# A change to a kernel

A Trainium2 kernel in raw Bass. Each change is traced through the code before it is run; then its result is given, and at the end why.

## The inputs

From the reference program:

~~~python
D_MODEL = 1024
BATCH = 1
SEQ = 512
DEPTH = 1
N_HEADS_NSA = 8
HEAD_DIM = 64
N_KV_GROUPS = 2
HPG = N_HEADS_NSA // N_KV_GROUPS
CMP_BLOCK = 32
CMP_STRIDE = 16
CMP_HIDDEN = 128
SEL_BLOCK = 64
N_SELECT = 16
WINDOW = 512
Q_BLOCK = 128
NSA_W = N_HEADS_NSA * HEAD_DIM
GMLP_WIDTH = 512
GMLP_GROUPS = 4
GMLP_CHUNK = 128
GMLP_GROUP_DIM = GMLP_WIDTH // GMLP_GROUPS
MEM_TOKENS = 256
MEM_HEADS = 4
MEM_HEAD_DIM = 128
MEM_W = MEM_HEADS * MEM_HEAD_DIM
D_FF = -(-8 * D_MODEL // (3 * 256)) * 256
KV_W = 2 * N_KV_GROUPS * HEAD_DIM
GATE_W = 3 * N_HEADS_NSA
IN_W = NSA_W + 3 * KV_W + 2 * GMLP_WIDTH + GATE_W
SPLITS = [NSA_W, NSA_W + KV_W, NSA_W + 2 * KV_W, NSA_W + 3 * KV_W, NSA_W + 3 * KV_W + 2 * GMLP_WIDTH]
EPS = 1e-6
NEG = -1e30
FORCE_SCORE = 1e6
kernel_name = "nsa_gmlp_griffin_gated_hybrid"
_drawn_inputs = setup_inputs
def setup_inputs(seed: int = 0) -> dict:
    key = jax.random.key(seed)
    ks = iter(jax.random.split(key, 40))
    L = DEPTH
    def w(shape, fan_in):
        return jax.random.normal(next(ks), shape, jnp.float32) * fan_in ** -0.5
    def gain(shape):
        return 1.0 + 0.02 * jax.random.normal(next(ks), shape, jnp.float32)
    def small(shape, s):
        return s * jax.random.normal(next(ks), shape, jnp.float32)
    return {
        "x": jax.random.normal(next(ks), (BATCH, SEQ, D_MODEL), jnp.float32),
        "mem": jax.random.normal(next(ks), (BATCH, MEM_TOKENS, D_MODEL), jnp.float32),
        "norm_mix": gain((L, D_MODEL)),
        "w_in": w((L, D_MODEL, IN_W), D_MODEL),
        "w_cmp_k1": w((L, CMP_BLOCK * HEAD_DIM, CMP_HIDDEN), CMP_BLOCK * HEAD_DIM),
        "w_cmp_k2": w((L, CMP_HIDDEN, HEAD_DIM), CMP_HIDDEN),
        "w_cmp_v1": w((L, CMP_BLOCK * HEAD_DIM, CMP_HIDDEN), CMP_BLOCK * HEAD_DIM),
        "w_cmp_v2": w((L, CMP_HIDDEN, HEAD_DIM), CMP_HIDDEN),
        "pe_cmp_k": small((L, CMP_BLOCK, HEAD_DIM), 0.1),
        "pe_cmp_v": small((L, CMP_BLOCK, HEAD_DIM), 0.1),
        "ln_sgu": gain((L, GMLP_WIDTH)),
        "w_spatial": w((L, GMLP_GROUPS, GMLP_CHUNK, GMLP_CHUNK), GMLP_CHUNK),
        "b_spatial": 1.0 + small((L, GMLP_GROUPS, GMLP_CHUNK), 0.1),
        "w_proj_a": w((L, NSA_W, D_MODEL), NSA_W),
        "w_proj_b": w((L, GMLP_WIDTH, D_MODEL), GMLP_WIDTH),
        "w_merge": w((L, D_MODEL, 2 * D_MODEL), D_MODEL),
        "b_merge": small((L, 2 * D_MODEL), 0.1),
        "w_out": w((L, D_MODEL, D_MODEL), D_MODEL),
        "norm_mem_q": gain((L, D_MODEL)),
        "norm_mem_kv": gain((L, D_MODEL)),
        "w_mq": w((L, D_MODEL, MEM_W), D_MODEL),
        "w_mkv": w((L, D_MODEL, 2 * MEM_W), D_MODEL),
        "w_mo": w((L, MEM_W, D_MODEL), MEM_W),
        "norm_ffn": gain((L, D_MODEL)),
        "w_gate_up": w((L, D_MODEL, 2 * D_FF), D_MODEL),
        "w_down": w((L, D_FF, D_MODEL), D_FF),
        "norm_final": gain((D_MODEL,)),
    }
def setup_inputs(seed=0):
    import zlib
    import numpy as np
    out = dict(_drawn_inputs(seed))
    spreads = {}
    factors = {'norm_mix': 4.487,
     'pe_cmp_k': 8.0,
     'pe_cmp_v': 3.872,
     'ln_sgu': 8.0,
     'b_merge': 3.118,
     'norm_mem_q': 8.0,
     'norm_mem_kv': 8.0,
     'norm_ffn': 12.814,
     'norm_final': 7.881}
    for name, (base, spread) in spreads.items():
        noise = np.random.default_rng([zlib.crc32(name.encode()), seed]).standard_normal(out[name].shape)
        drawn = base * np.exp(spread * noise) if base else spread * noise
        out[name] = __import__('jax').numpy.asarray(drawn.astype(out[name].dtype))
    for name, factor in factors.items():
        out[name] = (out[name] * factor).astype(out[name].dtype)
    return out
~~~

## The kernel

This version passes the check below. Parts that the changes do not touch are left out, as marked.

~~~python
from contextlib import ExitStack
import numpy as np
P = 128
T = 512
D = 1024
KT = D // P
TB = T // P
HD = 64
PAIRS = 4
NCMP = 31
CJ = 16
MEM = 256
MB = MEM // P
MH = 4
# ... lines 15 to 66 stand in the diff
def unit_off(qb):
    return P * qb * (qb + 1) // 2
def row_off(kb):
# ... lines 70 to 73 left out
class Steps:
    def __init__(self):
        self.base, self.k, self.turn = 0, 0, None
    def add(self):
# ... lines 78 to 86 left out
def build(nc, wpk, xT, memT, w1d, cst, bsp, out):
# ... lines 88 to 90 left out
    ALU, ACT, AX = mybir.AluOpType, mybir.ActivationFunctionType, mybir.AxisListType.X
    with ExitStack() as ctx:
# ... lines 93 to 95 left out
        def at(name, off, shape, dt=F32):
            n = int(np.prod(shape[1:]))
            assert off + n <= total, (name, off + n)
            return nc.alloc_sbuf_tensor_at(name, shape, dt, offset=base + 4 * off)
        def sem(name):
            return ctx.enter_context(nc.semaphore(name))
# ... lines 102 to 107 left out
        XH = at("x_hi", o, [P, KT, T], F32R)
        OUTT = at("out_t", o, [P, KT, T])
        o += KT * T
        XL = at("x_lo", o, [P, KT, T], F32R)
        o += KT * T
        CST = at("cst", o, [P, NCOL])
        o += NCOL
        ONES = at("ones", o, [P, P]); o += P
        RS = at("rs", o, [P, T]); o += T
        RSM = at("rs_mem", o, [P, MEM]); o += MEM
        ACC = at("acc", o, [P, T]); o += T
        SQ = at("sq", o, [P, 2, T]); o += 2 * T
        Z = at("z", o, [P, 4, T]); o += 4 * T
# ... lines 121 to 134 left out
        H = at("h", z0, [P, KT, T])
        U = at("u", z0, [P, 4, T])
        VT = at("v_tok", z0 + 2048, [P, TB, T])
        MK = at("mk", z0 + 4096, [P, MH, MEM])
        MV = at("mv", z0 + 5120, [P, MB, MH * P])
# ... lines 140 to 157 left out
        HZ = at("hz", z + 17216, [P, 2, 4 * NCMP])
        PP = at("pp", z + 13632, [P, 2, 1280])
        PT = at("pt", z + 16192, [P, 2, 1280])
# ... lines 161 to 170 stand in the diff
        MXL = at("mix_lo", z + 16384, [P, KT, T], F32R)
        HQ = at("hq", z + 20480, [P, 2, T])
        HH = at("hid_hi", z, [P, FT, T], F32R)
        HL = at("hid_lo", z + FT * T, [P, FT, T], F32R)
        def cc(name, a=0, b=None):
            c, w = COL[name]
            return CST[:, c + a:c + (w if b is None else b)]
        IDENT = cc("ident")
        LB = [ctx.enter_context(nc.psum_tensor(f"lin{i}", [P, T], F32)) for i in range(2)]
        SB = [ctx.enter_context(nc.psum_tensor(f"score{i}", [P, T], F32)) for i in range(3)]
        RB = [ctx.enter_context(nc.psum_tensor(f"turn{i}", [P, T], F32)) for i in range(2)]
        OB = ctx.enter_context(nc.psum_tensor("heads", [P, T], F32))
        w_loaded = [sem(f"w_loaded{s}") for s in range(SLOTS)]
        hi_ready = sem("hi_ready")
# ... lines 185 to 194 stand in the diff
        rms_ready = sem("rms_ready")
        panel_half = sem("panel_half")
        panel_free = sem("panel_free")
        s_done, s_free = sem("s_done"), sem("s_free")
        r_done, r_free = sem("r_done"), sem("r_free")
        o_done, o_free = sem("o_done"), sem("o_free")
# ... lines 201 to 211 left out
        mix_ready, mixhi_ready, mixlo_ready = sem("mix_ready"), sem("mixhi_ready"), sem("mixlo_ready")
        act_tanh = sem("act_tanh")
        hid_ready, hidhi_ready, hidlo_ready = sem("hid_ready"), sem("hidhi_ready"), sem("hidlo_ready")
# ... lines 215 to 239 left out
        def _(pool):
            pool.memset(ONES[:, :], 1.0 / D).then_inc(ones_ready, 1)
            pool.memset(PCT[:, :, :], 0.0).then_inc(ones_ready, 1)
            def split(i, s):
                pool.wait_ge(hi_ready, i + 1)
                pool.tensor_tensor(WL[:, s, :, :], WRAW[:, s, :, :], WH[:, s, :, :].bitcast(F32),
                                   ALU.subtract).then_inc(lo_ready, 1)
            with pool.Fori(0, NCHUNK // SLOTS) as g:
                for s in range(SLOTS):
                    split(g * SLOTS + s, s)
            for i in range(NCHUNK // SLOTS * SLOTS, NCHUNK):
# ... lines 251 to 260 stand in the diff
                s = i % SLOTS if s is None else s
                act.wait_ge(w_loaded[s], 16 * (i // SLOTS + 1) if turn is None else turn)
                act.activation(WH[:, s, :, :], WRAW[:, s, :, :], ACT.Copy).then_inc(hi_ready, 1)
# ... lines 264 to 300 stand in the diff
            act.activation(HZ[:, 1, :], HZ[:, 1, :], ACT.Tanh, scale=GC).then_inc(gelu_tanh, 1)
            def turned_values(n, off):
                act.wait_ge(r_done, n + 1)
# ... lines 304 to 307 left out
                ins.then_inc(r_free, 1)
            def keys_hi(off, width):
                act.activation(KH[:, :, off:off + width], KR[:, :, off:off + width], ACT.Copy).then_inc(keyhi_ready, 1)
# ... lines 311 to 327 stand in the diff
                def ahead(k):
                    i = C_ATT + k + 3
                    w_hi(i, i % SLOTS, (i // SLOTS + 1) * 16 + c * 16)
                def exps(u):
                    for qb in range(TB):
                        act.wait_ge(s_free, fil + (2 + 4 * u + qb + 1))
# ... lines 334 to 339 left out
                def turned(u):
                    for f in range(3):
                        k = 2 + 3 * u + f + (2 if u >= 2 else 0)
                        act.wait_ge(r_done, tur + (k + 1))
                        bank = RB[(R_ATT + k) % 2]
# ... lines 345 to 414 left out
            for half in range(2):
                for k in range(4):
                    n = 4 * half + k
                    act.wait_ge(mix_ready, n + 1)
                    act.activation(MXH[:, n, :], Z[:, 2 * (k % 2), :], ACT.Copy, scale=0.5).then_inc(mixhi_ready, 1)
                    w_hi(C_MRG + (4 if half == 0 else 16) + k + 3)
# ... lines 421 to 434 stand in the diff
                                   scale=CST[:, bass.ds(n + COL["gq"][0], 1)]).then_inc(xhi_ready, 1)
# ... lines 436 to 441 stand in the diff
                    if qb % 2 == 0:
                        act.wait_ge(p_max, 2 * n + qb // 2 + 1)
                    j = 4 * (n % 2) + qb
                    bank = SB[(F_CROSS + 2 * n + qb // 2) % 3]
                    ins = act.activation(P2[:, n % 2, qb, :], bank[:, (qb % 2) * MEM:(qb % 2 + 1) * MEM], ACT.Exp,
                                         bias=MN[:, j:j + 1], scale=-1.0, accum_out=DEN[:, j:j + 1])
                    if qb % 2:
# ... lines 449 to 466 stand in the diff
                n = k
                act.wait_ge(h_ready, KT + n + 1)
                act.activation(XH[:, n, :], H[:, n, :], ACT.Copy, scale=cc("gf", n, n + 1)).then_inc(xhi_ready, 1)
                act.wait_ge(acc_ready, 2 * KT + n - 1)
                act.activation(SQ[:, k % 2, :], H[:, n, :], ACT.Square).then_inc(sq_ready, 1)
# ... lines 472 to 474 left out
            with act.Fori(0, FT // 2) as r:
                for k in range(2):
# ... lines 477 to 483 left out
                    act.activation(HH[:, bass.ds(j, 1), :].rearrange("p a n -> p (a n)"), Z[:, 2 * k, :], ACT.Copy,
                                   scale=0.5).then_inc(hidhi_ready, 1)
# ... lines 486 to 494 left out
        def _(dve):
# ... lines 496 to 498 left out
            def x_lo(n, gain, count):
                dve.wait_ge(xhi_ready, count + 1)
                dve.scalar_tensor_tensor(XL[:, n, :], H[:, n, :], gain, XH[:, n, :].bitcast(F32),
                                         ALU.mult, ALU.subtract).then_inc(xlo_ready, 1)
            def add_square(count, first, k2):
                dve.wait_ge(sq_ready, count + 1)
                if first:
                    dve.tensor_copy(ACC[:, :], SQ[:, k2, :]).then_inc(acc_ready, 1)
                else:
                    dve.wait_ge(acc_ready, count)
                    dve.tensor_tensor(ACC[:, :], ACC[:, :], SQ[:, k2, :], ALU.add).then_inc(acc_ready, 1)
            def inverse(n_root, dst):
                dve.wait_ge(rms_ready, n_root)
                dve.reciprocal(dst, dst).then_inc(s_free, 1)
            def times_rms(p, dst, w=T, rs=None, lo=0, hi=P, dlo=None):
# ... lines 514 to 543 stand in the diff
            for s in range(2):
# ... lines 545 to 550 stand in the diff
                        for a in range(2):
                            src = KC[g * HD:(g + 1) * HD, s, :].rearrange(
# ... lines 553 to 557 left out
            def keys_in(p, off):
# ... lines 559 to 563 left out
                ins.then_inc(panel_free, 1)
            def keys_lo(n, off, width):
                dve.wait_ge(keyhi_ready, n)
                dve.tensor_tensor(KL[:, :, off:off + width], KR[:, :, off:off + width],
# ... lines 568 to 575 stand in the diff
            dve.tensor_scalar(HZ[:, 1, :], HZ[:, 1, :], GA, 1.0, ALU.mult, ALU.add).then_inc(dve_step, st.add())
            chain()
            dve.tensor_tensor(HZ[:, 1, :], HZ[:, 1, :], HZ[:, 0, :], ALU.mult).then_inc(gelu_arg, 1)
            dve.wait_ge(gelu_tanh, 1)
            dve.scalar_tensor_tensor(HZ[:, 1, :], HZ[:, 1, :], 1.0, HZ[:, 0, :], ALU.add, ALU.mult).then_inc(gelu_done, 1)
# ... lines 581 to 596 left out
            with dve.Fori(0, PAIRS) as c:
# ... lines 598 to 657 left out
                    dve.tensor_tensor(RC[:, e, :], RC[:, e, :], cc("valid"), ALU.mult).then_inc(dve_step, st.add())
# ... lines 659 to 675 left out
                dve.scalar_tensor_tensor(Z[:, 3, :], Z[:, 3, :], 1.0, Z[:, 2, :], ALU.add, ALU.mult).then_inc(gelu_done, 1)
                dve.wait_ge(chunk_used, C_ATT + 4 + c * 4)
                times_rms(P_ATT + 3, SIG[:, bass.ds(c, 1), :].rearrange("p a n -> p (a n)")).then_inc(panel_free, 1)
                weigh(3)
                dve.wait_ge(onhi_ready, c + 1)
                dve.tensor_tensor(ONL[:, bass.ds(c, 1), :].rearrange("p a n -> p (a n)"), OB[:, :],
# ... lines 682 to 688 stand in the diff
            chain()
            for b in range(TB):
# ... lines 691 to 693 left out
            dve.reciprocal(LS[:, :], LS[:, :]).then_inc(dve_step, st.add())
# ... lines 695 to 737 left out
            def clear_sum():
                dve.memset(ACC[:, :], 0.0).then_inc(dve_step, st.add())
# ... lines 740 to 745 stand in the diff
                    hn = H[:, bass.ds(n, 1), :].rearrange("p a n -> p (a n)")
                    dve.wait_ge(chunk_used, n + (C_OUT + 1))
                    dve.tensor_tensor(hn, hn, LB[(P_OUT + k) % 2][:, :], ALU.add).then_inc(h_ready, 1)
                    dve.wait_ge(h_ready, n + 1)
                    dve.wait_ge(xhi_ready, n + (KT + 1))
                    dve.scalar_tensor_tensor(XL[:, bass.ds(n, 1), :].rearrange("p a n -> p (a n)"), hn,
                                             CST[:, bass.ds(n + COL["gq"][0], 1)],
                                             XH[:, bass.ds(n, 1), :].rearrange("p a n -> p (a n)").bitcast(F32),
                                             ALU.mult, ALU.subtract).then_inc(xlo_ready, 1)
# ... lines 755 to 766 stand in the diff
                    dve.wait_ge(s_done, k + 1)
                    j = 4 * (n % 2) + 2 * f
                    dve.tensor_reduce(MN[:, j:j + 2], SB[k % 3][:, :].rearrange("p (b m) -> p b m", b=2), AX,
                                      ALU.min).then_inc(p_max, 1)
            def cross_weigh(n):
                dve.wait_ge(s_free, F_CROSS + 2 * n + 2)
                j = 4 * (n % 2)
                dve.reciprocal(RD[:, j:j + 4], DEN[:, j:j + 4]).then_inc(dve_step, st.add())
                chain()
                for qb in range(TB):
                    ins = dve.tensor_scalar(P2[:, n % 2, qb, :], P2[:, n % 2, qb, :], RD[:, j + qb:j + qb + 1], None, ALU.mult)
                ins.then_inc(p_ready, 1)
# ... lines 779 to 792 stand in the diff
                if n % 2 == 0:
                    dve.wait_ge(panel_half, KT + n // 2 + 1)
                else:
                    dve.wait_ge(chunk_used, C_MO + n // 2 + 1)
                dve.tensor_tensor(H[:, n, :], H[:, n, :], LB[(P_MO + n) % 2][:, :], ALU.add).then_inc(h_ready, 1)
                dve.wait_ge(xhi_ready, 2 * KT + n + 1)
                dve.scalar_tensor_tensor(XL[:, n, :], H[:, n, :], cc("gf", n, n + 1), XH[:, n, :].bitcast(F32),
                                         ALU.mult, ALU.subtract).then_inc(xlo_ready, 1)
# ... lines 801 to 830 left out
            for n in range(KT):
                dve.scalar_tensor_tensor(OUTT[:, n, :], H[:, n, :], cc("gfin", n, n + 1), RS[:, :],
                                         ALU.mult, ALU.mult).then_inc(out_ready, 1)
        @block.tensor
        def _(pe):
            def bank_free(p):
                q = p - 2
                if q < 0:
# ... lines 839 to 864 stand in the diff
                if s is not None:
                    pe.wait_ge(s, v)
            X = [(k, XH[:, k, :], XL[:, k, :]) for k in range(KT)]
            def s_bank(n, turn=None):
                if n >= 3:
                    pe.wait_ge(s_free, n - 2 if turn is None else turn * F_PAIR + (n - 2))
                return SB[n % 3]
            def r_bank(n, turn=None):
                if n >= 2:
                    pe.wait_ge(r_free, n - 1 if turn is None else turn * R_PAIR + (n - 1))
                return RB[n % 2]
# ... lines 876 to 903 stand in the diff
                for b in range(TB):
                    ins = pe.transpose(bank[:, b * P:(b + 1) * P], Z[:, z, b * P:(b + 1) * P], IDENT)
                ins.then_inc(r_done, 1)
# ... lines 907 to 917 stand in the diff
                        for u in range(CJ):
                            ins = pe.matmul(bank[:, s * 2 * NCMP:(s + 1) * 2 * NCMP], W1[:, s, u, :], G[:, s, u, :],
                                            start=u == 0, stop=u == CJ - 1)
                    ins.then_inc(s_done, 1)
                if j == 4:
                    turn_values(R_SLC, C_IN + 3, 2)
                    pe.wait_ge(gelu_done, 1)
                    bank = s_bank(F_CMP)
# ... lines 926 to 933 left out
            bank = r_bank(R_GATE)
# ... lines 935 to 938 left out
            with pe.Fori(0, PAIRS) as c:
# ... lines 940 to 950 left out
                def scores(u, qb):
                    bank = s_bank(F_ATT + 2 + 4 * u + qb, c)
                    w = (qb + 1) * P
                    query_key(bank[:, 0:w], u // 2, qb, (KS, KW)[u % 2], w).then_inc(s_done, 1)
                def turn(u, f):
                    bank = r_bank(R_ATT + turn_fill(u, f), c)
# ... lines 957 to 977 left out
                for e in range(2):
                    pe.wait_ge(q_ready, c * 2 + (e + 1))
                    bank = s_bank(F_ATT + e, c)
# ... lines 981 to 1020 left out
                for m in range(2):
                    bank = r_bank(R_ATT + 8 + m, c)
# ... lines 1023 to 1042 left out
            for k in range(4):
                x_panel(C_MRG + k, P_MRG + k)
                if k == 1:
                    pe.wait_ge(vn_ready, TB)
                    for g in range(4):
                        bank = s_bank(F_SGU + g)
                        ws, _ = COL["ws"]
# ... lines 1050 to 1056 left out
                two_panels(n)
            for k in range(8):
                x_panel(C_MRG + 8 + k, P_MRG + 12 + k)
# ... lines 1060 to 1071 stand in the diff
                        qb = 2 * f + b
                        ins = pe.matmul(bank[:, b * MEM:(b + 1) * MEM], HQ[:, n % 2, qb * P:(qb + 1) * P], MK[:, n, :],
                                        start=True, stop=True)
                    ins.then_inc(s_done, 1)
# ... lines 1076 to 1122 stand in the diff
                free(P_GU + j)
                panel(C_GU + j, (P_GU + j) % 2, X)
            with pe.Fori(1, FT // 2) as r:
# ... lines 1126 to 1143 stand in the diff
def kernel(**inputs):
    import concourse.bacc as bacc
    from concourse import mybir
# ... lines 1147 to 1155 left out
    mrg, mkv = tiles(f["w_merge"][0]), tiles(f["w_mkv"][0])
    pa, pb = tiles(f["w_proj_a"][0]), tiles(f["w_proj_b"][0])
    wo, mq, mo = tiles(f["w_out"][0]), tiles(f["w_mq"][0]), tiles(f["w_mo"][0])
    gu, dn = tiles(f["w_gate_up"][0]), tiles(f["w_down"][0])
    pack = np.zeros((NCHUNK, P, KT, P), w_in.dtype)
    at = 0
    def put(x, u0=0):
# ... lines 1163 to 1170 stand in the diff
    for c in range(PAIRS):
        put(win[c])
        put(win[10 + c])
        put(win[14 + c])
        put(mrg[c])
    for half in range(2):
# ... lines 1177 to 1179 left out
        for n in range(4 * half, 4 * half + 4):
            put(mrg[KT + n])
        for n in range(4 * half, 4 * half + 4):
            pack[at, :, 0:4] = pa[n]
# ... lines 1184 to 1191 stand in the diff
    for j in range(FT):
        put(gu[j])
        put(gu[FT + j])
# ... lines 1195 to 1198 left out
    cst = np.zeros((P, NCOL), w_in.dtype)
# ... lines 1200 to 1204 left out
    col("gmix", by_tile(f["norm_mix"][0]))
    col("gmem", by_tile(f["norm_mem_kv"][0]))
    col("gq", by_tile(f["norm_mem_q"][0]))
    col("gf", by_tile(f["norm_ffn"][0]))
    col("gfin", by_tile(f["norm_final"]))
    col("bm", by_tile(f["b_merge"][0]))
    col("lng", by_tile(f["ln_sgu"][0]))
# ... lines 1212 to 1245 left out
~~~

## The check

Each version is built for the chip and then run in the instruction-level simulator with its race detector on. The run must end, and the outputs must be finite and agree with the reference within bounds. A version can fail by a data race, a semaphore race, a deadlock, NaN or inf, wrong values, a read of memory that it has not written, or a refusal by the build. The simulator fills memory that was never written with NaN and refuses most reads of bytes that still belong to an earlier tile.

## Change 1, to the kernel above

~~~diff
--- before.py
+++ after.py
@@ -15,52 +15,55 @@
 FT = 2816 // P
 SLOTS = 4
 CW = KT * P
-C_MEM, N_MEM = 0, 8
-C_IN = C_MEM + N_MEM
-N_IN = 7
+C_IN, N_IN = 0, 7
 C_ATT = C_IN + N_IN
 N_ATT = 4 * PAIRS
 C_MRG = C_ATT + N_ATT
 N_MRG = 20
 C_OUT = C_MRG + N_MRG
-C_MQ = C_OUT + KT
-C_MO = C_MQ + MH
+CROSS = ("k0", "k1", "q0", "v0", "q1", "v1", "k2", "q2", "v2", "k3", "q3", "v3")
+C_X = C_OUT + KT
+C_MO = C_X + len(CROSS)
 C_GU = C_MO + KT // 2
 C_DN = C_GU + 2 * FT
 NCHUNK = C_DN + 3 * KT
 P_ATT = C_ATT
 P_MRG = C_MRG
 P_OUT = P_MRG + 28
-P_MQ = P_OUT + KT
-P_MO = P_MQ + MH
+P_X = P_OUT + KT
+P_MO = P_X + len(CROSS)
 P_GU = P_MO + KT
 P_DN = P_GU + 2 * FT
 C_AB = [C_MRG + 4 + n for n in range(4)] + [C_MRG + 16 + n for n in range(4)]
 P_AB = [P_MRG + 4 + 2 * n for n in range(4)] + [P_MRG + 20 + 2 * n for n in range(4)]
-FREE_MQ = P_OUT
-FREE_GU = FREE_MQ + MH
-F_MEMRMS, F_XRMS, F_HID, F_CMP = 0, 1, 2, 3
-F_ATT, F_PAIR = 4, 18
+FREE_X = P_OUT
+FREE_GU = FREE_X + len(CROSS)
+F_XRMS, F_HID, F_CMP = 0, 1, 2
+F_ATT, F_PAIR = 3, 18
 F_SGU = F_ATT + F_PAIR * PAIRS
-F_QRMS = F_SGU + 4
+F_MEMRMS = F_SGU + 4
+F_QRMS = F_MEMRMS + 1
 F_CROSS = F_QRMS + 1
 F_FRMS = F_CROSS + 2 * MH
 F_ORMS = F_FRMS + 1
-R_MEM, R_SLC, R_WIN, R_GATE = 0, 4, 5, 6
-R_ATT, R_PAIR = 7, 16
-R_CROSS = R_ATT + R_PAIR * PAIRS
+R_SLC, R_WIN, R_GATE = 0, 1, 2
+R_ATT, R_PAIR = 3, 16
+R_X = R_ATT + R_PAIR * PAIRS
+R_VT = [R_X + n for n in (0, 5, 6, 9)]
+R_CT = [R_X + n for n in (1, 3, 7, 10)]
 KS, KW, KC_ = 0, T, 2 * T
 KEYW = KC_ + 32
 VS, VW, VC_ = 0, 256, 512
 KVW = VC_ + HD
-_cols = [("gmix", KT), ("gmem", KT), ("gq", KT), ("gf", KT), ("gfin", KT), ("bm", 2 * KT), ("lng", 4),
-         ("slope", 8), ("valid", TB), ("eps", 1), ("eps4", 1), ("w2k", P), ("w2v", HD), ("pe", 64),
+_cols = [("gmix", KT), ("eps", 1), ("eps4", 1), ("gmem", KT), ("gq", KT), ("gf", KT), ("gfin", KT),
+         ("bm", 2 * KT), ("lng", 4), ("slope", 8), ("valid", TB), ("w2k", P), ("w2v", HD), ("pe", 64),
          ("ident", P), ("tri", P), ("tab", 640), ("ws", 4 * P)]
 COL, NCOL = {}, 0
 for _n, _w in _cols:
     COL[_n] = (NCOL, _w)
     NCOL += _w
 NCOL += -NCOL % 8
+FEW = COL["w2k"][0]
 MASKED = 1e32
 SC_MEM = float(P) ** -0.5
 GC, GA = 0.7978845608028654, 0.044715
@@ -161,10 +164,11 @@
         PC = at("pc", z + 18752, [P, 2, TB, 32])
         PCT = at("pct", z + 19008, [P, 2, T])
         DN = at("dn", z + 20032, [P, 2, 640])
-        MRAW = at("mem_raw", z + 8192, [P, KT, MEM])
-        MSQ = at("mem_sq", z + 10240, [P, KT, MEM])
-        MHH = at("mem_hi", z + 13600, [P, KT, MEM], F32R)
-        MHL = at("mem_lo", z + 15648, [P, KT, MEM], F32R)
+        MRAW = at("mem_raw", z + 20480, [P, KT, MEM])
+        MSQ = at("mem_sq", z + 4096, [P, KT, MEM])
+        MSUM = at("mem_sum", z + 6144, [P, MEM])
+        MHH = at("mem_hi", z + 8192, [P, KT, MEM], F32R)
+        MHL = at("mem_lo", z + 10240, [P, KT, MEM], F32R)
         OSH = at("os_hi", z + 8192, [P, 4, T], F32R)
         OSL = at("os_lo", z + 10240, [P, 4, T], F32R)
         MXH = at("mix_hi", z + 12288, [P, KT, T], F32R)
@@ -185,10 +189,12 @@
         lo_ready = sem("lo_ready")
         chunk_used = sem("chunk_used")
         cst_loaded, mem_loaded = sem("cst_loaded"), sem("mem_loaded")
-        x_loaded = [sem("x_loaded0"), sem("x_loaded1")]
+        tables_loaded = sem("tables_loaded")
+        x_loaded = [sem(f"x_loaded{m}") for m in range(KT // 2)]
         w1_loaded, bsp_loaded, h_loaded = sem("w1_loaded"), sem("bsp_loaded"), sem("h_loaded")
         ones_ready = sem("ones_ready")
         memhi_ready, memlo_ready, memsq_ready = sem("memhi_ready"), sem("memlo_ready"), sem("memsq_ready")
+        memsum_ready = sem("memsum_ready")
         xhi_ready, xlo_ready = sem("xhi_ready"), sem("xlo_ready")
         sq_ready, acc_ready = sem("sq_ready"), sem("acc_ready")
         h_ready = sem("h_ready")
@@ -251,10 +257,10 @@
                 split(i, i % SLOTS)
         @block.scalar
         def _(act):
-            act.dma_start(CST[:, :], cst).then_inc(cst_loaded, 16)
-            act.dma_start(MRAW[:, :, :], memT).then_inc(mem_loaded, 16)
-            for m in range(2):
-                act.dma_start(H[:, 4 * m:4 * m + 4, :], xT[:, 4 * m:4 * m + 4, :]).then_inc(x_loaded[m], 16)
+            act.dma_start(CST[:, 0:FEW], cst[:, 0:FEW]).then_inc(cst_loaded, 16)
+            for m in range(KT // 2):
+                act.dma_start(H[:, 2 * m:2 * m + 2, :], xT[:, 2 * m:2 * m + 2, :]).then_inc(x_loaded[m], 16)
+            act.dma_start(CST[:, FEW:NCOL], cst[:, FEW:NCOL]).then_inc(tables_loaded, 16)
             act.dma_start(W1[:, :, :, :], w1d).then_inc(w1_loaded, 16)
             act.dma_start(BB[:, :, :], bsp.partition_broadcast(P)).then_inc(bsp_loaded, 16)
             def w_hi(i, s=None, turn=None):
@@ -264,37 +270,25 @@
             def root(n, width, eps_bank, dst):
                 act.wait_ge(s_done, n + 1)
                 act.activation(dst, eps_bank[:, 0:width], ACT.Sqrt, bias=cc("eps")).then_inc(rms_ready, 1)
-            def x_tile(n, gain, count):
-                act.activation(XH[:, n, :], H[:, n, :], ACT.Copy, scale=gain).then_inc(xhi_ready, 1)
-                if count >= 2:
-                    act.wait_ge(acc_ready, count - 1)
-                act.activation(SQ[:, count % 2, :], H[:, n, :], ACT.Square).then_inc(sq_ready, 1)
+            def square(n):
+                if n >= 2:
+                    act.wait_ge(acc_ready, n - 1)
+                act.activation(SQ[:, n % 2, :], H[:, n, :], ACT.Square).then_inc(sq_ready, 1)
             w_hi(0)
             act.wait_ge(cst_loaded, 16)
-            act.wait_ge(mem_loaded, 16)
-            for k in range(KT):
-                act.activation(MHH[:, k, :], MRAW[:, k, :], ACT.Copy, scale=cc("gmem", k, k + 1)).then_inc(memhi_ready, 1)
-            w_hi(1)
-            act.activation(MSQ[:, :, :], MRAW[:, :, :], ACT.Square).then_inc(memsq_ready, 1)
+            for n in range(KT):
+                act.wait_ge(x_loaded[n // 2], 16)
+                act.activation(XH[:, n, :], H[:, n, :], ACT.Copy, scale=cc("gmix", n, n + 1)).then_inc(xhi_ready, 1)
+                if n == 3:
+                    w_hi(1)
+                if n >= 4:
+                    square(n - 4)
             w_hi(2)
-            root(F_MEMRMS, MEM, SB[F_MEMRMS % 3], RSM[:, :])
-            for i in range(N_MEM):
-                w_hi(i + 3)
-                act.wait_ge(x_loaded[i // 4], 16)
-                x_tile(i, cc("gmix", i, i + 1), i)
-                if i > 4:
-                    n = i - 5
-                    act.wait_ge(r_done, R_MEM + n + 1)
-                    act.activation(MV[:, :, n * P:(n + 1) * P], RB[(R_MEM + n) % 2][:, 0:MEM].rearrange(
-                        "p (b c) -> p b c", b=MB), ACT.Copy).then_inc(r_free, 1)
-            w_hi(11)
-            act.wait_ge(r_done, R_MEM + 4)
-            act.activation(MV[:, :, 3 * P:4 * P], RB[(R_MEM + 3) % 2][:, 0:MEM].rearrange(
-                "p (b c) -> p b c", b=MB), ACT.Copy).then_inc(r_free, 1)
+            for n in range(4, KT):
+                square(n)
             root(F_XRMS, T, SB[F_XRMS % 3], RS[:, :])
-            w_hi(12)
-            w_hi(13)
-            w_hi(14)
+            for i in range(3, 7):
+                w_hi(i)
             act.wait_ge(s_free, F_HID + 1)
             act.activation(HZ[:, 1, :], HZ[:, 0, :], ACT.Square).then_inc(gelu_sq, 1)
             act.wait_ge(gelu_arg, 1)
@@ -311,17 +305,17 @@
             turned_values(R_SLC, VS)
             act.wait_ge(panel_free, C_IN + 3)
             keys_hi(KS, T)
-            w_hi(15)
+            w_hi(7)
             act.wait_ge(panel_free, C_IN + 5)
             keys_hi(KW, T)
             turned_values(R_WIN, VW)
             act.wait_ge(s_free, F_CMP + 1)
             keys_hi(KC_, 32)
-            w_hi(16)
+            w_hi(8)
             act.wait_ge(r_done, R_GATE + 1)
             act.activation(GT[:, :, :], RB[R_GATE % 2][:, 0:TB * 24].rearrange("p (b c) -> p b c", b=TB),
                            ACT.Tanh, scale=0.5).then_inc(r_free, 1)
-            w_hi(17)
+            w_hi(9)
             act.wait_ge(ones_ready, 2)
             with act.Fori(0, PAIRS) as c:
                 pan, fil, tur = P_ATT + c * 4, F_ATT + c * F_PAIR, R_ATT + c * R_PAIR
@@ -421,14 +415,20 @@
                 if half == 0:
                     act.wait_ge(oslo_ready, 4)
                     act.dma_start(H[:, :, :], xT).then_inc(h_loaded, 16)
+                    act.dma_start(MRAW[:, :, :], memT).then_inc(mem_loaded, 16)
                     for k in range(4):
                         gate_tile(k, P_MRG + 12 + k, C_MRG + 8 + k, 4 + k)
                     for k in range(4):
                         gate_tile(4 + k, P_MRG + 16 + k, C_MRG + 12 + k, KT + 4 + k)
+            act.wait_ge(mem_loaded, 16)
+            act.activation(MSQ[:, :, :], MRAW[:, :, :], ACT.Square).then_inc(memsq_ready, 1)
             with act.Fori(0, 2) as r:
                 for k in range(4):
                     n = r * 4 + k
                     act.wait_ge(h_ready, n + 1)
+                    act.activation(MHH[:, bass.ds(n, 1), :].rearrange("p a n -> p (a n)"),
+                                   MRAW[:, bass.ds(n, 1), :].rearrange("p a n -> p (a n)"), ACT.Copy,
+                                   scale=CST[:, bass.ds(n + COL["gmem"][0], 1)]).then_inc(memhi_ready, 1)
                     act.wait_ge(acc_ready, n + (KT - 1))
                     hn = H[:, bass.ds(n, 1), :].rearrange("p a n -> p (a n)")
                     act.activation(XH[:, bass.ds(n, 1), :].rearrange("p a n -> p (a n)"), hn, ACT.Copy,
@@ -436,6 +436,8 @@
                     act.activation(SQ[:, k % 2, :], hn, ACT.Square).then_inc(sq_ready, 1)
                     i = C_OUT + 3 + k
                     w_hi(i, i % SLOTS, r * 16 + (i // SLOTS + 1) * 16)
+            root(F_MEMRMS, MEM, SB[F_MEMRMS % 3], RSM[:, :])
+            w_hi(C_X + 3)
             root(F_QRMS, T, SB[F_QRMS % 3], RS[:, :])
             def cross_exp(n):
                 for qb in range(TB):
@@ -449,18 +451,41 @@
                         ins.then_inc(s_free, 1)
             def cross_turned(n):
                 for b in range(MB):
-                    k = R_CROSS + 2 * n + b
+                    k = R_CT[n] + b
                     act.wait_ge(r_done, k + 1)
                     act.activation(PT2[:, n % 2, b, :], RB[k % 2][:, :], ACT.Copy).then_inc(r_free, 1)
             def cross_o(n):
                 act.wait_ge(o_done, PAIRS + n + 1)
                 act.activation(OXH[:, n, :], OB[:, :], ACT.Copy).then_inc(onhi_ready, 1)
-            for n in range(MH):
-                cross_exp(n)
-                w_hi(C_MQ + n + 3)
-                if n:
-                    cross_turned(n - 1)
-                    cross_o(n - 1)
+            def memory_values(n):
+                act.wait_ge(r_done, R_VT[n] + 1)
+                act.activation(MV[:, :, n * P:(n + 1) * P], RB[R_VT[n] % 2][:, 0:MEM].rearrange(
+                    "p (b c) -> p b c", b=MB), ACT.Copy).then_inc(r_free, 1)
+            w_hi(C_X + 4)
+            w_hi(C_X + 5)
+            cross_exp(0)
+            w_hi(C_X + 6)
+            memory_values(0)
+            w_hi(C_X + 7)
+            cross_exp(1)
+            cross_turned(0)
+            w_hi(C_X + 8)
+            w_hi(C_X + 9)
+            cross_o(0)
+            cross_turned(1)
+            w_hi(C_X + 10)
+            memory_values(1)
+            cross_exp(2)
+            cross_o(1)
+            w_hi(C_X + 11)
+            w_hi(C_MO)
+            memory_values(2)
+            cross_turned(2)
+            w_hi(C_MO + 1)
+            cross_exp(3)
+            cross_o(2)
+            memory_values(3)
+            w_hi(C_MO + 2)
             cross_turned(3)
             cross_o(3)
             for k in range(KT):
@@ -514,30 +539,14 @@
                 rs = RS if rs is None else rs
                 return dve.tensor_tensor(dst, LB[p % 2][lo:hi, 0:w], rs[lo:hi, 0:w], ALU.mult)
             dve.wait_ge(cst_loaded, 16)
-            for g in range(4):
-                w = CST[:, COL["ws"][0] + g * P:COL["ws"][0] + (g + 1) * P]
-                dve.tensor_tensor(w, w, cc("tri"), ALU.mult)
+            for n in range(KT):
+                x_lo(n, cc("gmix", n, n + 1), n)
+                if n >= 4:
+                    add_square(n - 4, n == 4, n % 2)
+            for n in range(4, KT):
+                add_square(n, False, n % 2)
             dve.tensor_scalar(BH[:, :], cc("bm"), 0.5, None, ALU.mult).then_inc(o_free, 1)
-            dve.wait_ge(mem_loaded, 16)
-            for k in range(KT):
-                dve.wait_ge(memhi_ready, k + 1)
-                dve.scalar_tensor_tensor(MHL[:, k, :], MRAW[:, k, :], cc("gmem", k, k + 1), MHH[:, k, :].bitcast(F32),
-                                         ALU.mult, ALU.subtract).then_inc(memlo_ready, 1)
-            inverse(1, RSM[:, :])
-            for i in range(N_MEM):
-                dve.wait_ge(x_loaded[i // 4], 16)
-                x_lo(i, cc("gmix", i, i + 1), i)
-                add_square(i, i == 0, i % 2)
-                dve.wait_ge(s_free, 1)
-                dve.wait_ge(chunk_used, i + 1)
-                if i < MH:
-                    times_rms(i, MK[:, i, :], MEM, RSM).then_inc(panel_free, 1)
-                else:
-                    if i >= MH + 2:
-                        dve.wait_ge(r_done, R_MEM + i - MH - 1)
-                    times_rms(i, Z[:, i % 2, 0:MEM], MEM, RSM).then_inc(panel_free, 1)
-            inverse(2, RS[:, :])
-            dve.wait_ge(memlo_ready, KT)
+            inverse(1, RS[:, :])
             dve.memset(KR[:, :, KC_:KEYW], 0.0).then_inc(dve_step, st.add())
             dve.memset(KV[:, :, VC_:KVW], 0.0).then_inc(dve_step, st.add())
             dve.wait_ge(s_free, F_XRMS + 1)
@@ -545,6 +554,8 @@
                 dve.wait_ge(chunk_used, C_IN + s + 1)
                 times_rms(C_IN + s, KC[:, s, :]).then_inc(panel_free, 1)
                 dve.wait_ge(panel_free, C_IN + s + 1)
+                if s == 0:
+                    dve.wait_ge(tables_loaded, 16)
                 pe, _ = COL["pe"]
                 for g in range(2):
                     for par in range(2):
@@ -568,8 +579,10 @@
                                   KH[:, :, off:off + width].bitcast(F32), ALU.subtract).then_inc(keylo_ready, 1)
             keys_in(C_IN + 2, KS)
             dve.wait_ge(chunk_used, C_IN + 4)
-            dve.wait_ge(r_done, R_MEM + 4)
             times_rms(C_IN + 3, Z[:, 2, :]).then_inc(panel_free, 1)
+            for g in range(4):
+                w = CST[:, COL["ws"][0] + g * P:COL["ws"][0] + (g + 1) * P]
+                dve.tensor_tensor(w, w, cc("tri"), ALU.mult)
             dve.wait_ge(s_done, F_HID + 1)
             dve.tensor_copy(HZ[:, 0, :], SB[F_HID % 3][:, 0:4 * NCMP]).then_inc(s_free, 1)
             dve.wait_ge(gelu_sq, 1)
@@ -682,7 +695,7 @@
                                   ONH[:, bass.ds(c, 1), :].rearrange("p a n -> p (a n)").bitcast(F32),
                                   ALU.subtract).then_inc(o_free, 1)
             st.leave(PAIRS)
-            dve.wait_ge(r_free, R_CROSS)
+            dve.wait_ge(r_free, R_X)
             for b in range(TB):
                 ins = dve.bn_stats(BN[:, b, :], VT[:, b, :])
             ins.then_inc(dve_step, st.add())
@@ -740,6 +753,8 @@
                 chain()
             clear_sum()
             dve.wait_ge(h_loaded, 16)
+            dve.wait_ge(memsq_ready, 1)
+            dve.tensor_reduce(MSUM[:, :], MSQ[:, :, :].rearrange("p k t -> p t k"), AX, ALU.add).then_inc(memsum_ready, 1)
             with dve.Fori(0, 2) as r:
                 for k in range(4):
                     n = r * 4 + k
@@ -755,12 +770,29 @@
                     dve.wait_ge(sq_ready, n + (KT + 1))
                     dve.wait_ge(acc_ready, n + KT)
                     dve.tensor_tensor(ACC[:, :], ACC[:, :], SQ[:, k % 2, :], ALU.add).then_inc(acc_ready, 1)
-            inverse(3, RS[:, :])
-            dve.wait_ge(s_free, F_QRMS + 1)
+                    dve.wait_ge(memhi_ready, n + 1)
+                    dve.scalar_tensor_tensor(MHL[:, bass.ds(n, 1), :].rearrange("p a n -> p (a n)"),
+                                             MRAW[:, bass.ds(n, 1), :].rearrange("p a n -> p (a n)"),
+                                             CST[:, bass.ds(n + COL["gmem"][0], 1)],
+                                             MHH[:, bass.ds(n, 1), :].rearrange("p a n -> p (a n)").bitcast(F32),
+                                             ALU.mult, ALU.subtract).then_inc(memlo_ready, 1)
+            inverse(2, RSM[:, :])
+            dve.wait_ge(s_free, F_MEMRMS + 1)
             def cross_q(n):
-                dve.wait_ge(chunk_used, C_MQ + n + 1)
-                dve.scalar_tensor_tensor(HQ[:, n % 2, :], LB[(P_MQ + n) % 2][:, :], -SC_MEM, RS[:, :],
+                j = CROSS.index(f"q{n}")
+                dve.wait_ge(chunk_used, C_X + j + 1)
+                dve.scalar_tensor_tensor(HQ[:, n % 2, :], LB[(P_X + j) % 2][:, :], -SC_MEM, RS[:, :],
                                          ALU.mult, ALU.mult).then_inc(panel_free, 1)
+            def memory_key(n):
+                j = CROSS.index(f"k{n}")
+                dve.wait_ge(chunk_used, C_X + j + 1)
+                times_rms(P_X + j, MK[:, n, :], MEM, RSM).then_inc(panel_free, 1)
+            def memory_value(n):
+                j = CROSS.index(f"v{n}")
+                dve.wait_ge(chunk_used, C_X + j + 1)
+                if n >= 2:
+                    dve.wait_ge(r_done, R_VT[n - 2] + 1)
+                times_rms(P_X + j, Z[:, n % 2, 0:MEM], MEM, RSM).then_inc(panel_free, 1)
             def cross_max(n):
                 for f in range(2):
                     k = F_CROSS + 2 * n + f
@@ -779,14 +811,31 @@
             def cross_o_lo(n):
                 dve.wait_ge(onhi_ready, PAIRS + n + 1)
                 dve.tensor_tensor(OXL[:, n, :], OB[:, :], OXH[:, n, :].bitcast(F32), ALU.subtract).then_inc(o_free, 1)
+            memory_key(0)
+            memory_key(1)
+            inverse(3, RS[:, :])
+            dve.wait_ge(s_free, F_QRMS + 1)
             cross_q(0)
-            for n in range(MH):
-                cross_max(n)
-                if n < 3:
-                    cross_q(n + 1)
-                cross_weigh(n)
-                if n:
-                    cross_o_lo(n - 1)
+            memory_value(0)
+            cross_max(0)
+            cross_weigh(0)
+            cross_q(1)
+            cross_max(1)
+            memory_value(1)
+            cross_weigh(1)
+            memory_key(2)
+            cross_o_lo(0)
+            cross_q(2)
+            cross_max(2)
+            cross_o_lo(1)
+            memory_value(2)
+            cross_weigh(2)
+            memory_key(3)
+            cross_q(3)
+            cross_max(3)
+            cross_o_lo(2)
+            memory_value(3)
+            cross_weigh(3)
             cross_o_lo(3)
             clear_sum()
             for n in range(KT):
@@ -839,26 +888,30 @@
                     return None, 0
                 if q < P_OUT:
                     return panel_free, q + 1
-                if q < P_MQ:
+                if q < P_X:
                     return h_ready, q - P_OUT + 1
                 if q < P_MO:
-                    return panel_free, FREE_MQ + q - P_MQ + 1
+                    return panel_free, FREE_X + q - P_X + 1
                 if q < P_GU:
                     return h_ready, KT + q - P_MO + 1
                 if q < P_DN:
                     return panel_free, FREE_GU + q - P_GU + 1
                 return h_ready, 2 * KT + q - P_DN + 1
-            def panel(i, bank, units, w=T, shift=None, first=True, last=True, done=None):
+            def panel(i, bank, units, w=T, shift=None, first=True, last=True, done=None, ready=None):
                 s = i % SLOTS
-                if first or len(units) == KT or units[0][0] == 0:
-                    pe.wait_ge(lo_ready, i + 1 if shift is None else shift + (i + 1))
+                if shift is None:
+                    pe.wait_ge(lo_ready, i + 1)
+                else:
+                    pe.wait_ge(lo_ready, shift + (i + 1))
                 for m, (u, hi, lo) in enumerate(units):
+                    if ready is not None:
+                        pe.wait_ge(ready[0], ready[1] + m)
                     end = last and m == len(units) - 1
                     dst = LB[bank][:, 0:w]
                     pe.matmul(dst, WH[:, s, u, :], hi, start=first and m == 0, stop=False)
                     pe.matmul(dst, WH[:, s, u, :], lo, start=False, stop=False)
                     ins = pe.matmul(dst, WL[:, s, u, :], hi, start=False, stop=end)
-                if last or len(units) == KT:
+                if last or units[-1][0] == KT - 1:
                     ins.then_inc(chunk_used if done is None else done, 1)
             def free(p):
                 s, v = bank_free(p)
@@ -876,28 +929,7 @@
             def mean_square(n, count):
                 pe.wait_ge(acc_ready, count)
                 pe.matmul(s_bank(n)[:, :], ONES[:, :], ACC[:, :], start=True, stop=True).then_inc(s_done, 1)
-            M = [(k, MHH[:, k, :], MHL[:, k, :]) for k in range(KT)]
             pe.wait_ge(ones_ready, 1)
-            def memory_turn(n):
-                pe.wait_ge(panel_free, MH + n + 1)
-                bank = r_bank(R_MEM + n)
-                for b in range(MB):
-                    ins = pe.transpose(bank[:, b * P:(b + 1) * P], Z[:, n % 2, b * P:(b + 1) * P], IDENT)
-                ins.then_inc(r_done, 1)
-            for i in range(N_MEM):
-                if i == 0:
-                    pe.wait_ge(memlo_ready, KT)
-                free(i)
-                panel(C_MEM + i, i % 2, M, MEM)
-                if i == 0:
-                    pe.wait_ge(memsq_ready, 1)
-                    for k in range(KT):
-                        ins = pe.matmul(SB[F_MEMRMS][:, 0:MEM], ONES[:, :], MSQ[:, k, :], start=k == 0, stop=k == KT - 1)
-                    ins.then_inc(s_done, 1)
-                if i > MH:
-                    memory_turn(i - MH - 1)
-            mean_square(F_XRMS, KT)
-            pe.wait_ge(xlo_ready, KT)
             def turn_values(n, p, z):
                 pe.wait_ge(panel_free, p + 1)
                 bank = r_bank(n)
@@ -907,11 +939,17 @@
             for j in range(N_IN):
                 i = C_IN + j
                 free(i)
-                panel(i, i % 2, X)
                 if j == 0:
-                    memory_turn(3)
+                    panel(i, i % 2, X, ready=(xlo_ready, 1))
+                elif j == 1:
+                    panel(i, i % 2, X[0:4], last=False)
+                    mean_square(F_XRMS, KT)
+                    panel(i, i % 2, X[4:KT], first=False)
+                else:
+                    panel(i, i % 2, X)
                 if j == 3:
                     pe.wait_ge(w1_loaded, 16)
+                    pe.wait_ge(tables_loaded, 16)
                     pe.wait_ge(g_ready, 2)
                     bank = s_bank(F_HID)
                     for s in range(2):
@@ -1060,12 +1098,14 @@
             for n in range(4, 8):
                 two_panels(n)
             MX = [(k, MXH[:, k, :], MXL[:, k, :]) for k in range(KT)]
-            pe.wait_ge(mixlo_ready, KT)
             for j in range(KT):
                 free(P_OUT + j)
-                panel(C_OUT + j, (P_OUT + j) % 2, MX)
+                panel(C_OUT + j, (P_OUT + j) % 2, MX, ready=(mixlo_ready, 1) if j == 0 else None)
+                if j == KT - 2:
+                    pe.wait_ge(memsum_ready, 1)
+                    pe.matmul(s_bank(F_MEMRMS)[:, 0:MEM], ONES[:, :], MSUM[:, :], start=True, stop=True).then_inc(s_done, 1)
             def cross_scores(n):
-                pe.wait_ge(panel_free, FREE_MQ + n + 1)
+                pe.wait_ge(panel_free, FREE_X + CROSS.index(f"q{n}") + 1)
                 for f in range(2):
                     bank = s_bank(F_CROSS + 2 * n + f)
                     for b in range(2):
@@ -1076,47 +1116,66 @@
             def cross_turn(n):
                 pe.wait_ge(p_ready, 16 + n + 1)
                 for b in range(MB):
-                    bank = r_bank(R_CROSS + 2 * n + b)
+                    bank = r_bank(R_CT[n] + b)
                     for qb in range(TB):
                         ins = pe.transpose(bank[:, qb * P:(qb + 1) * P], P2[:, n % 2, qb, b * P:(b + 1) * P], IDENT)
                     ins.then_inc(r_done, 1)
             def cross_values(n):
                 pe.wait_ge(o_free, PAIRS + n + 1)
+                pe.wait_ge(r_free, R_VT[n] + 1)
                 for b in range(MB):
-                    pe.wait_ge(r_free, R_CROSS + 2 * n + b + 1)
+                    pe.wait_ge(r_free, R_CT[n] + b + 1)
                     ins = pe.matmul(OB[:, :], MV[:, b, n * P:(n + 1) * P], PT2[:, n % 2, b, :], start=b == 0, stop=b == MB - 1)
                 ins.then_inc(o_done, 1)
-            def mq_panel(n):
-                free(P_MQ + n)
-                panel(C_MQ + n, (P_MQ + n) % 2, X)
-            pe.wait_ge(xlo_ready, 2 * KT)
-            mq_panel(0)
+            M = [(k, MHH[:, k, :], MHL[:, k, :]) for k in range(KT)]
+            def cross_panel(name, ready=None):
+                j = CROSS.index(name)
+                free(P_X + j)
+                panel(C_X + j, (P_X + j) % 2, X if name[0] == "q" else M, T if name[0] == "q" else MEM, ready=ready)
+            def memory_turn(n):
+                pe.wait_ge(panel_free, FREE_X + CROSS.index(f"v{n}") + 1)
+                bank = r_bank(R_VT[n])
+                for b in range(MB):
+                    ins = pe.transpose(bank[:, b * P:(b + 1) * P], Z[:, n % 2, b * P:(b + 1) * P], IDENT)
+                ins.then_inc(r_done, 1)
+            cross_panel("k0", ready=(memlo_ready, 1))
+            cross_panel("k1")
             mean_square(F_QRMS, 2 * KT)
-            mq_panel(1)
+            cross_panel("q0", ready=(xlo_ready, KT + 1))
+            cross_panel("v0")
             cross_scores(0)
-            mq_panel(2)
+            cross_panel("q1")
+            memory_turn(0)
+            cross_scores(1)
             cross_turn(0)
-            cross_scores(1)
+            cross_panel("v1")
+            cross_panel("k2")
             cross_values(0)
-            mq_panel(3)
             cross_turn(1)
+            cross_panel("q2")
+            memory_turn(1)
             cross_scores(2)
             cross_values(1)
+            cross_panel("v2")
+            cross_panel("k3")
+            cross_panel("q3")
+            memory_turn(2)
             cross_turn(2)
             cross_scores(3)
             cross_values(2)
+            cross_panel("v3")
+            memory_turn(3)
             cross_turn(3)
             cross_values(3)
-            pe.wait_ge(o_free, PAIRS + MH + 1)
             for m in range(KT // 2):
                 for b in range(2):
                     free(P_MO + 2 * m + b)
                     panel(C_MO + m, (P_MO + b) % 2, [(4 * b + k, OXH[:, k, :], OXL[:, k, :]) for k in range(4)],
-                          done=panel_half if b == 0 else None)
-            pe.wait_ge(xlo_ready, 3 * KT)
+                          done=panel_half if b == 0 else None,
+                          ready=(o_free, PAIRS + 2) if m == b == 0 else None)
             for j in range(2):
                 free(P_GU + j)
-                panel(C_GU + j, (P_GU + j) % 2, X)
+                panel(C_GU + j, (P_GU + j) % 2, X, ready=(xlo_ready, 2 * KT + 1) if j == 0 else None)
                 if j == 0:
                     mean_square(F_FRMS, 3 * KT)
             for j in range(2, 4):
@@ -1126,18 +1185,12 @@
                 for j in range(4):
                     pe.wait_ge(panel_free, r * 4 + (FREE_GU + j - 1))
                     panel(C_GU + j, (P_GU + j) % 2, X, shift=r * 4)
-            pe.wait_ge(hidlo_ready, FT)
             HID = [(k % KT, HH[:, k, :], HL[:, k, :]) for k in range(FT)]
-            def down(n, shift=None):
+            for n in range(KT):
+                free(P_DN + n)
                 for m in range(3):
-                    panel(C_DN + 3 * n + m, (P_DN + n) % 2, HID[KT * m:KT * (m + 1)], shift=shift,
-                          first=m == 0, last=m == 2)
-            for n in range(2):
-                free(P_DN + n)
-                down(n)
-            for n in range(2, KT):
-                free(P_DN + n)
-                down(n)
+                    panel(C_DN + 3 * n + m, (P_DN + n) % 2, HID[KT * m:KT * (m + 1)], first=m == 0, last=m == 2,
+                          ready=(hidlo_ready, KT * m + 1) if n == 0 else None)
             mean_square(F_ORMS, 4 * KT)
 def arena_base(nc, arena, total):
     return nc.sbuf_base - 4 * total
@@ -1163,8 +1216,6 @@
         nonlocal at
         pack[at, :, u0:u0 + x.shape[1]] = x
         at += 1
-    for n in range(8):
-        put(mkv[n])
     for n in range(4, 10):
         put(win[n])
     put(tiles(gates)[0])
@@ -1184,8 +1235,9 @@
             put(pb[n], 4)
     for n in range(8):
         put(wo[n])
-    for n in range(MH):
-        put(mq[n])
+    for name in CROSS:
+        n = int(name[1])
+        put({"k": mkv[n], "v": mkv[MH + n], "q": mq[n]}[name[0]])
     for m in range(4):
         pack[at, :, 0:4] = mo[2 * m]
         put(mo[2 * m + 1], 4)
~~~

### Trace

1. Hunks in order.
- Constants: the 8 memory chunks leave the front, and 12 CROSS chunks (k, q, v) replace the 4 mq chunks. F_, R_ and P_ are renumbered, and CST columns are reordered with a split at FEW.
- Buffers: MRAW z+20480, MSQ z+4096, MSUM z+6144, MHH z+8192, MHL z+10240.
- Semaphores: tables_loaded, four x_loaded, memsum_ready.
- ACT: split CST and x DMAs, new opening order, w_hi numbers, late memT DMA, MSQ, MHH in the C_OUT loop, new cross order.
- DVE: new opening, later `ws` masking, MSUM reduction, MHL, new cross order.
- PE: `panel` gains `ready`, panel 1 is split around mean_square, new cross order, per-unit waits.
- Host: pack order.

2. Numbering: C_ATT=7, C_MRG=23, C_OUT=43, C_X=51, C_MO=63, C_GU=67, C_DN=111, NCHUNK=135. The front loses 8 chunks and the cross part gains 8, so C_MO onward is unchanged. C_ATT moves by 8, a multiple of SLOTS. P_ATT=7, P_OUT=51, P_X=59, P_MO=71, P_GU=79. The pack writes win, gates, attention, merge, wo, CROSS, mo in that order, which agrees.

3. CST. Is a column read before its DMA? FEW starts at w2k, so gmix, eps, the gains and bm come with cst_loaded. DVE waits `tables_loaded` at s == 0, before `pe`, tri and ws. PE waits for it at j == 3, before the w2 matmul and the first IDENT transpose at j == 4. This closes. The masked ws is followed by many DVE increments before `vn_ready`, on which PE waits.

4. Opening. ACT writes XH 0..3 and converts chunk 1, then at n=4 writes XH4 and square(0). DVE at n=4 does x_lo(4) on xhi 5, then add_square(0) on sq 1. ACT square(2) at n=6 needs acc 1, already given. square(4) needs acc 3, from DVE's n=6 trip. DVE reads H after `xhi_ready`, which follows ACT's `x_loaded[n // 2]` wait. No cycle.

5. Panel 1. X[0:4] with last=False: units[-1][0]=3, so no chunk_used. mean_square waits acc 8 and uses SB[0]. X[4:8] has start False and stop at the end, then increments once. ACT's root waits s_done 1, with chunks 0 to 2 already converted, so PE can reach it. w_hi(6) needs chunk 2 used. Panel 2 needs panel_free 1, which comes from DVE after inverse(1). Closed.

6. Does the new increment condition break other panels? Down panels m=0,1 end at index 7 and increment; m=2 ends at HID index 5 but has last=True. Its ready values run 1..8, 9..16, 17..22, matching FT=22. For MO the waits are o_free 6..9: BH gives 1, the pairs give 4, and the cross o_lo steps give 6..9. q0 waits xlo 9..16, and GU waits 17..24. These match the producers shown.

7. Score fills: F_XRMS 0, F_HID 1, F_CMP 2, F_ATT 3, SGU 75..78, MEMRMS 79, QRMS 80, cross 81..88. MEMRMS waits s_free 77 and uses SB[1], last filled by 76. inverse(2) gives s_free 80 and inverse(3) gives 81. rms_ready order is x, mem, q, which agrees with inverse(1), (2), (3).

8. Memory buffers. MHH and MHL lie exactly on OSH and OSL. Is PE still reading those? MHH n waits `h_ready` n+1, which DVE gives after out panel n; PE starts out panels after all merge panels and runs matmuls in program order. MSQ and MSUM are written after ACT has passed mix_ready 8, whose final values need every merge panel. MRAW spans z+20480..22528, up to the end of HL, over DN (up to 21312) and HQ (up to 21504). Its DMA follows `oslo_ready` 4, after the attention. HQ is first written by cross_q(0) after DVE passed memhi 8 and read MRAW itself. Where SIG, P2, PT2, OXH and OXL lie is left out. SIG is live beside DN in attention, so it cannot begin at 20480.

9. C_OUT loop. DVE reduces MSQ after `memsq_ready`; ACT needs only mem_loaded for it. On trip n=0, ACT waits h_ready 1, writes MHH0, then XH0; DVE waits xhi 9, sq 9, then memhi 1. On n=7 DVE waits memhi 8 and makes memlo 8. Does the MSUM matmul at j=6 block? Its input precedes DVE's whole loop. `p k t -> p t k` only permutes free dimensions, so partitions stay in dim 0, as the Trainium skill's SBUF page requires. GpSimd and DMA touch no PSUM here.

10. Cross orders. PE panels and DVE frees both run k0 k1 q0 v0 q1 v1 k2 q2 v2 k3 q3 v3, so each `FREE_X + index + 1` names its own panel. R fills by PE: v0 67, c0 68-69, c1 70-71, v1 72, v2 73, c2 74-75, v3 76, c3 77-78. R_VT offsets 0,5,6,9 and R_CT 1,3,7,10 match, and ACT frees in the same order.

11. Deadlock? w_hi(i) is taken to need chunk i-4 used (the loader is left out).
- First: w_hi(C_X+4), (C_X+5) need k0, k1. exp(0) needs scores(0), after v0, whose chunk C_X+3 is converted.
- Then memory_values(0) needs turn 67, and exp(1) needs q1, whose chunk C_X+4 is converted. w_hi(C_X+9) needs v1, which uses chunk C_X+5. DVE takes v1 before weigh(1), and PE runs v1 before turn(1).
- Middle: k2 uses C_X+6; values(0) needs r_free 70, given by cross_turned(0). q2 uses C_X+7, and memory_turn(1) needs r_free 71.
- Late: q3 uses C_X+10, converted before exp(2), and waits for v2's free, which DVE gives before weigh(2). turn(2)'s second bank needs r_free 74, from memory_values(2).
- Last: v3 waits for k3's free, given before cross_q(3). memory_values(3) follows cross_o(2), whose values(2) precede v3 on PE. All progress.

12. Buffer reuse. HQ[0] rewritten by cross_q(2): DVE passed s_done for scores(0). P2[0] rewritten by exp(2): ACT passed r_done 70. PT2[0] rewritten by cross_turned(2): ACT passed o_done for values(0). Z[0] for v2 waits r_done 68; Z[1] for v3 waits 73. MV waits r_free of its own fill. MN[0:4] rewritten by cross_max(2) follows weigh(0)'s s_free wait. Each closes.

13. No printed line yields a fault. The riskiest access is MRAW over DN and HQ, closed by `act.wait_ge(oslo_ready, 4)` and DVE's memhi wait. What remains is unseen placement of P2, PT2, OXH, OXL against MHH and MHL, which now live through the v3 panel. The forecast is a pass.

Verdict before the run: it passes the check (chance of passing: 80 in 100).

### Result

The version passed the check.

## Why change 1 passed

A near version failed with a data race:

~~~text
RaceCondition: Single-core race (core 0)
READ(mv_79) without proper synchronization with prior op WRITE(mv_79) which is Activation instruction #362, but this READ is only synchronized with Activation instructions through #359.
Prior Instruction I-849 : ACT Activation wait:S[r_done]>=73 out=[dt.float32@mv_79_set+128:[[1024, 128], [512, 2], [1, 128]]] in=[dt.float32@turn0_set:[[512, 128], [1, 256]], 0, 1, 0] func=ActivationFunctionType.Copy  update:S[r_free]++1
[cut]
~~~

From that version to this one:

~~~diff
--- before.py
+++ after.py
@@ -1123,4 +1123,5 @@
             def cross_values(n):
                 pe.wait_ge(o_free, PAIRS + n + 1)
+                pe.wait_ge(r_free, R_VT[n] + 1)
                 for b in range(MB):
                     pe.wait_ge(r_free, R_CT[n] + b + 1)
~~~

The place most easily broken is the PE read of `MV` in `cross_values(1)`. ACT writes that slice in `memory_values(1)` and signals it with `r_free`.

With R_X = 67, turn fills are v0 67, c0 68-69, c1 70-71, v1 72, v2 73, c2 74-75, v3 76, c3 77-78. The waits on `R_CT[n] + b + 1` reach 70, 72, 76 and 79. The values fills free at 68, 73, 74 and 77. Heads 0, 2 and 3 are therefore covered by their later turned fills. Head 1 is not, since v1 is turned after c1: 72 is less than 73.

`pe.wait_ge(r_free, R_VT[n] + 1)` supplies the 73. The near version lacks only that line. Its message names ACT's write at `mv_79_set+128` (slice n = 1) with `r_done]>=73`, and says the read is synchronized only through #359 while the write is #362. Between `cross_turned(1)` and `memory_values(1)` ACT also runs `w_hi(C_X + 10)`. No other printed PE wait before that matmul implies r_free 73: `memory_turn(1)` asks for 71, and `o_free` for 6.

The rule comes from code and message: a count on a shared semaphore covers only fills up to that count, so the wait must reach the producer's own increment unless another wait implies it.

The trace in hindsight. The forecast was right. Step 12 decided it with "MV waits r_free of its own fill", and step 10's fill numbers support it. The trace did not work out that only head 1 depends on this wait (73 against 72), and step 13 named MRAW as the riskiest access instead. Step 8 and step 13 rest partly on left-out placements (SIG, P2, PT2, OXH, OXL), and step 11 on the left-out loader. The pass settles those doubts for the simulator; nothing here shows a chip run.

To carry over. When a change interleaves two kinds of fill on one counting semaphore, compare for each consumer the highest count it waits for with the count of every fill it reads, since the order of the fills may differ from one head to the next.
